# A change to a kernel

A Trainium2 kernel in raw Bass. Each change is traced through the code before it is run; then its result is given, and at the end why.

## The inputs

From the reference program:

~~~python
D_MODEL = 1024
BATCH = 1
SEQ = 512
DEPTH = 1
N_MEM = 256
GDN_HEADS = 8
GDN_DK = 128
GDN_DV = 128
GDN_KW = GDN_HEADS * GDN_DK
GDN_VW = GDN_HEADS * GDN_DV
SHORT_CONV = 4
CHUNK = 64
CONV_CH = D_MODEL
CONV_WIDTH = 31
XATTN_HEADS = 4
XATTN_HD = D_MODEL // XATTN_HEADS
D_FF = 2816
QKV_W = 2 * GDN_KW + GDN_VW
IN_SIZES = (QKV_W, GDN_VW, GDN_HEADS, GDN_HEADS, 2 * CONV_CH, 2 * D_MODEL)
IN_WIDTH = QKV_W + GDN_VW + 2 * GDN_HEADS + 2 * CONV_CH + 2 * D_MODEL
DN_ALPHA = (2 * DEPTH) ** 0.25
DN_BETA = (8 * DEPTH) ** -0.25
LN_EPS = 1e-5
RMS_EPS = 1e-6
_first_inputs = first_inputs
_narrow_inputs = first_inputs
HEAD_DIM = 64
RET_HEADS = 8
NSA_HEADS = 8
NSA_KV_HEADS = 2
NSA_GROUP = NSA_HEADS // NSA_KV_HEADS
D_RET = RET_HEADS * HEAD_DIM
D_NSA = NSA_HEADS * HEAD_DIM
D_MIX = D_RET + D_NSA
D_KV = NSA_KV_HEADS * HEAD_DIM
N_BRANCH = 3
RET_CHUNK = 128
ROPE_THETA = 10000.0
CMP_BLOCK = 32
CMP_STRIDE = 16
CMP_HIDDEN = 256
SLC_BLOCK = 64
SLC_TOPK = 16
EPS = 1e-6
def setup_inputs(seed=0):
    out = dict(first_inputs(seed))
    for name, value in second_inputs(seed + 1).items():
        if name != "x":
            out[name + "_2"] = value
    for name, value in third_inputs(seed + 2).items():
        if name != "x":
            out[name + "_3"] = value
    return out
def setup_inputs(seed=0):
    import zlib
    import numpy as np
    out = dict(_drawn_inputs(seed))
    spreads = {}
    factors = {'b_gate_3': 8.0}
    for name, (base, spread) in spreads.items():
        noise = np.random.default_rng([zlib.crc32(name.encode()), seed]).standard_normal(out[name].shape)
        drawn = base * np.exp(spread * noise) if base else spread * noise
        out[name] = __import__('jax').numpy.asarray(drawn.astype(out[name].dtype))
    for name, factor in factors.items():
        out[name] = (out[name] * factor).astype(out[name].dtype)
    return out
~~~

## The kernel

This version passes the check below. Parts that the changes do not touch are left out, as marked.

~~~python
import numpy as np
import concourse.bass as bass
from concourse import mybir
F32 = mybir.dt.float32
F32R = mybir.dt.float32r
ACT = mybir.ActivationFunctionType
ALU = mybir.AluOpType
AX = mybir.AxisListType
P = 128
T = 512
D = 1024
KC = D // P
# ... lines 13 to 15 left out
N_MEM = 256
ALPHA = 2.0 ** 0.25
LN_EPS = 1e-5
RMS_EPS = 1e-6
NEG = -1e30
GDN_HEADS = 8
GDN_DK = 128
# ... lines 23 to 27 left out
HD = 64
# ... lines 29 to 36 left out
MLA_QK = 96
# ... lines 38 to 46 left out
FIRST_TILE, TILES = {}, {}
N_TILES = 0
for _name, _n in STREAM:
    FIRST_TILE[_name], TILES[_name] = N_TILES, _n
# ... lines 51 to 68 left out
    def __init__(self, sem):
        self.sem, self.base, self.pending, self.times = sem, 0, 0, 1
    def at(self, n):
        return n + self.base
    def n(self, by=1, times=1):
        self.pending += by * times
        return by
# ... lines 76 to 79 left out
        at = (nc.sbuf_base + 63) // 64 * 64
# ... lines 81 to 83 left out
        self.raw = place("weights_raw", [P, 2, 16, P], F32, at)
        self.whi = place("weights_hi", [P, 2, 16, P], F32R, at + 2 * tile)
        self.wlo = place("weights_lo", [P, 2, 16, P], F32R, at + 4 * tile)
# ... lines 87 to 89 left out
        self.pair = place("pair_scratch", [P, 2 * KC, T], F32, at)
        at += 2 * KC * T * 4
        self.A = place("arena", [P, 56, T], F32, at)
# ... lines 93 to 105 left out
        self.ps = nc.alloc_psum_tensor("psum", [P, 8, 512], F32)
    def s(self, name):
        if name not in self.signals:
            self.signals[name] = Signal(self.nc.alloc_semaphore(name))
        return self.signals[name]
    def eps(self, value):
        return self.vec("eps", {LN_EPS: 0, RMS_EPS: 1, 1.0: 2, 64 * RMS_EPS: 3}[value])
    def mat(self, name):
        return self.mats[:, MAT[name], :]
    def vec(self, name, c=0, n=1):
        return self.vecs[:, VEC[name] + c:VEC[name] + c + n]
# ... lines 117 to 122 left out
    return FIRST_TILE[names[0]], sum(TILES[n] for n in names)
def tile_loop(eng, names, body, unroll=False, peeled=0):
    first, n = span(names)
    pairs = (n - peeled - 2) // 2
    done = peeled
# ... lines 128 to 136 left out
def stream_load(K, sp, name, between=None):
# ... lines 138 to 155 left out
def stream_split_lo(K, pool, name, after=None, ahead=False):
# ... lines 157 to 170 left out
def stream_act(K, act, name, evac=None, unroll=False, first=None, ahead=False):
# ... lines 172 to 181 left out
def stream_dve(K, dve, name, evac, unroll=False):
    tile_loop(dve, name, lambda t, g, uses, slot, times: evac(t, g, slot, times), unroll)
def three_products(K, out, whi, wlo, xhi, xlo, start, stop):
    K.nc.tensor.matmul(out, whi, xhi, start=start, stop=False)
    K.nc.tensor.matmul(out, whi, xlo, start=False, stop=False)
    return K.nc.tensor.matmul(out, wlo, xhi, start=False, stop=stop)
def stream_pe(K, pe, name, n=T, t0=0, split=False, x=None, ready="x_split", mid=None):
    xhi, xlo = x or (K.xhi, K.xlo)
    free = [K.s("bank_free_0"), K.s("bank_free_1")]
    done = [K.s("first_done"), K.s("tile_done")]
# ... lines 192 to 227 left out
    eng.wait_ge(K.s(("first_done", "tile_done")[j]).sem, g + 1)
# ... lines 229 to 249 left out
    def __init__(self, K):
        self.K = K
    def pool(self, pool):
        K = self.K
# ... lines 254 to 264 left out
    done, split = K.s("y_hi_done"), K.s("y_split")
# ... lines 266 to 270 left out
def split_chunks(K, dve, unit, n=KC, width=T, x=None, own=KC):
    s, other = K.s("x_hi_done"), K.s("x_hi_act")
# ... lines 273 to 287 left out
def cast_chunks(K, act, unit, own, width=T, x=None):
# ... lines 289 to 293 left out
def phase_ffn_in(K, name, weight=0.5, norm=None):
    nc = K.nc
    ahead = "half" if isinstance(norm, ShiftedAffine) else False
# ... lines 297 to 341 left out
    first, n = FIRST_TILE[name], TILES[name]
    whole = n - 4
    norm = ShiftNorm(K, first + n - 1, lambda eng, c: eng.wait_ge(s("sum_taken").sem, s("sum_taken").at(c + 1)),
                     K.pair[:, 0:8, :], K.pair[:, 8:12, :], 0, whole)
# ... lines 346 to 367 left out
                    last.then_inc(K.s(("first_done", "tile_done")[j]).sem, 1)
# ... lines 369 to 375 left out
                    last.then_inc(K.s(("first_done", "tile_done")[j]).sem, 1)
# ... lines 377 to 398 left out
class ShiftNorm:
    MEAN, VAR, FACTOR, EARLY = 4, 5, 7, 2
    def __init__(self, K, last, wait_chunk, squares, scratch, shift_bank, t0=0, alpha=ALPHA):
        self.K, self.last, self.wait_chunk, self.squares, self.t0, self.alpha = K, last, wait_chunk, squares, t0, alpha
        self.total, self.moved, self.total_sq, self.mean_sq = [scratch[:, i, :] for i in range(4)]
        self.shift = K.ps[:, shift_bank, :]
    def chunk(self, c):
        return self.K.A[:, c, :]
    def centre(self, c, scale):
        s = self.K.s("centred")
        self.K.nc.vector.scalar_tensor_tensor(self.chunk(c), self.shift, -2.0 / scale, self.chunk(c), ALU.mult, ALU.add).then_inc(s.sem, s.n())
# ... lines 410 to 417 left out
            dve.wait_ge(self.K.s("centred").sem, self.K.s("centred").at(c + 1))
    def dve_chunk(self, dve, c):
        K, s, v = self.K, self.K.s, self.K.nc.vector
# ... lines 421 to 430 left out
            dve.wait_ge(s("shift_ready").sem, s("shift_ready").at(1))
# ... lines 432 to 436 left out
                dve.wait_ge(s("moved_sum").sem, s("moved_sum").at(1))
            v.tensor_tensor(self.moved, self.chunk(4) if c == 5 else self.moved, self.chunk(c), ALU.add).then_inc(
                s("moved_sum").sem, s("moved_sum").n())
    def dve_last(self, dve):
        K, s, v = self.K, self.K.s, self.K.nc.vector
        mean = K.ps[:, self.MEAN, :]
        dve.wait_ge(s("mean_ready").sem, s("mean_ready").at(1))
        v.tensor_copy(self.mean_sq, mean).then_inc(s("mean_copied").sem, s("mean_copied").n())
        dve.wait_ge(s("mean_copied").sem, s("mean_copied").at(1))
        v.tensor_tensor(self.mean_sq, self.mean_sq, mean, ALU.mult).then_inc(s("mean_squared").sem, s("mean_squared").n())
        dve.wait_ge(s("var_ready").sem, s("var_ready").at(1))
        dve.wait_ge(s("mean_squared").sem, s("mean_squared").at(1))
        v.tensor_tensor(self.mean_sq, self.mean_sq, K.ps[:, self.VAR, :], ALU.subtract).then_inc(s("var_made").sem, s("var_made").n())
        for c in range(self.EARLY):
            v.tensor_tensor(self.chunk(c), self.chunk(c), mean, ALU.subtract).then_inc(s("shifted").sem, s("shifted").n())
    def pe_mid(self, pe, t):
        K, s = self.K, self.K.s
        if t == 2:
            pe.wait_ge(s("shift_sum").sem, s("shift_sum").at(3))
            K.nc.tensor.matmul(self.shift, K.mat("mean"), self.total, start=True, stop=True).then_inc(
                s("shift_ready").sem, s("shift_ready").n())
    def pe_last(self, pe):
        K, s, mm = self.K, self.K.s, self.K.nc.tensor.matmul
        mean, var = K.ps[:, self.MEAN, :], K.ps[:, self.VAR, :]
        pe.wait_ge(s("moved_sum").sem, s("moved_sum").at(2))
        mm(mean, K.mat("mean"), self.moved, start=True, stop=False)
        self.wait_centred(pe, 7)
        mm(mean, K.mat("mean"), self.chunk(7), start=False, stop=True).then_inc(s("mean_ready").sem, s("mean_ready").n())
        pe.wait_ge(s("square_sum").sem, s("square_sum").at(6))
        mm(var, K.mat("mean"), self.total_sq, start=True, stop=False)
        pe.wait_ge(s("squared").sem, s("squared").at(8))
        mm(var, K.mat("mean"), self.squares[:, 7, :], start=False, stop=True).then_inc(s("var_ready").sem, s("var_ready").n())
    def square(self, act, chunks):
        s = self.K.s
        for c in chunks:
            self.wait_centred(act, c)
            self.K.nc.scalar.activation(self.squares[:, c, :], self.chunk(c), ACT.Square).then_inc(s("squared").sem, s("squared").n())
    def act_tile(self, act, t):
        if t - self.t0 == 2:
            self.square(act, range(0, 5))
        if t - self.t0 == 3:
            self.square(act, range(5, 7))
    def act_last(self, act):
        split_hi_half(self.K, act, self.last + 2, 0)
        self.square(act, [7])
        split_hi_half(self.K, act, self.last + 2, 1)
        self.root(act)
    def root(self, act):
        K, s = self.K, self.K.s
        act.wait_ge(s("var_made").sem, s("var_made").at(1))
        K.nc.scalar.activation(K.ps[:, self.FACTOR, :], self.mean_sq, ACT.Abs_reciprocal_sqrt, bias=K.eps(LN_EPS), scale=-1.0).then_inc(
            s("root_made").sem, s("root_made").n())
# ... lines 489 to 491 left out
            pool.wait_ge(s("squared").sem, s("squared").at(c + 1))
            if c >= 2:
                pool.wait_ge(s("square_sum").sem, s("square_sum").at(c - 1))
            self.K.nc.gpsimd.tensor_tensor(self.total_sq, self.squares[:, 0, :] if c == 1 else self.total_sq, self.squares[:, c, :],
                                           ALU.add).then_inc(s("square_sum").sem, s("square_sum").n())
    def pool_tile(self, pool, t):
        if t - self.t0 == 2:
            self.add_squares(pool, range(1, 5))
        if t - self.t0 == 3:
            self.add_squares(pool, range(5, 7))
    def pool_last(self, pool):
        split_lo_half(self.K, pool, self.last + 2, 0)
def split_hi_half(K, act, g, half):
    if g >= N_TILES:
        return
    slot, rows = g % 2, slice(8 * half, 8 * half + 8)
    if not half:
        act.wait_ge(K.s(f"raw_loaded_{slot}").sem, (g // 2 + 1) * 16)
        act.wait_ge(K.s("tile_done").sem, g - 1)
    ins = K.nc.scalar.activation(K.whi[:, slot, rows, :], K.raw[:, slot, rows, :], ACT.Copy)
    if half:
        ins.then_inc(K.s("hi_ready").sem, 1)
def hi_ahead(K, act, name):
    for half in range(2):
        split_hi_half(K, act, FIRST_TILE[name] + 1, half)
# ... lines 517 to 519 left out
def split_lo_half(K, pool, g, half):
    if g >= N_TILES:
        return
    slot, rows = g % 2, slice(8 * half, 8 * half + 8)
    pool.wait_ge(K.s("hi_ready").sem, g + 1)
    ins = K.nc.gpsimd.tensor_tensor(K.wlo[:, slot, rows, :], K.raw[:, slot, rows, :], K.whi[:, slot, rows, :].bitcast(F32),
                                    ALU.subtract)
    if half:
        ins.then_inc(K.s("lo_ready").sem, 1)
class ShiftedAffine:
    def __init__(self, K, g, b, split=True, hi="x_hi_done", done="x_split"):
        self.hi, self.done = hi, done
        self.K, self.g, self.b, self.split = K, g, b, split
    def act(self, act, chunks=range(KC)):
        K, s = self.K, self.K.s
        for c in chunks:
            act.wait_ge(s("scaled").sem, s("scaled").at(c + 1))
            x, kw = K.A[:, c, :], {"bias": K.vec(self.b, c), "scale": K.vec(self.g, c)}
            if self.split:
                K.nc.scalar.activation(K.xhi[:, c, :], x, ACT.Identity, **kw).then_inc(s(self.hi).sem, s(self.hi).n())
            K.nc.scalar.activation(x, x, ACT.Identity, **kw).then_inc(s("normed").sem, s("normed").n())
    def dve(self, dve, same_block=False):
        K, s, v, early = self.K, self.K.s, self.K.nc.vector, ShiftNorm.EARLY
        if same_block:
            dve.wait_ge(s("root_made").sem, s("root_made").at(1))
        for c in range(KC):
            x = K.A[:, c, :]
            if same_block:
                dve.wait_ge(s("shifted").sem, s("shifted").at(c + 1))
            elif c >= early:
                dve.wait_ge(s("shifted").sem, s("shifted").at(c - early + 1))
            v.tensor_tensor(x, x, K.ps[:, ShiftNorm.FACTOR, :], ALU.mult).then_inc(s("scaled").sem, s("scaled").n())
            if c + early < KC:
                x = K.A[:, c + early, :]
                v.tensor_tensor(x, x, K.ps[:, ShiftNorm.MEAN, :], ALU.subtract).then_inc(s("shifted").sem, s("shifted").n())
    def pool(self, pool, chunks=range(KC)):
        K, s = self.K, self.K.s
        for c in chunks:
            pool.wait_ge(s(self.hi).sem, s(self.hi).at(c + 1))
# ... lines 559 to 610 stand in the diff
def split_lows(K, pool, first_unit, also=None):
    for c in range(KC):
        pool.wait_ge(K.s("x_hi_done").sem, K.s("x_hi_done").at(c + 1))
        if also:
            pool.wait_ge(also.sem, also.at(c + 1))
        K.nc.gpsimd.tensor_tensor(K.xlo[:, c, :], K.A[:, first_unit + c, :], K.xhi[:, c, :].bitcast(F32),
                                  ALU.subtract).then_inc(K.s("x_split").sem, K.s("x_split").n())
class Affine:
    def __init__(self, K, src, g, b, func=ACT.Identity, split=True):
        self.K, self.src, self.g, self.b, self.func, self.split = K, src, g, b, func, split
# ... lines 621 to 642 stand in the diff
            if load:
                load(sp)
            stream_load(K, sp, names, between)
# ... lines 646 to 648 left out
        def _(pool):
            if norm:
                norm.pool(pool)
# ... lines 652 to 659 stand in the diff
                beside.pe_start(pe_)
            if pe:
                pe(pe_)
            else:
                stream_pe(K, pe_, names, split=presplit is not None or norm is not None, mid=shift and shift.pe_mid)
            if pe_last:
# ... lines 666 to 673 stand in the diff
        def _(act_):
            if norm:
                norm.act(act_)
            def evac(t, g, slot, times):
                if act:
                    act(act_, t, g, slot)
                if shift:
                    shift.act_tile(act_, t)
            stream_act(K, act_, names, evac, True,
                       presplit is not None and (lambda: cast_chunks(K, act_, presplit, OWN_CASTS, width, presplit_to)), ahead)
            if shift:
# ... lines 685 to 696 stand in the diff
                norm.dve(dve_)
            if beside:
                beside.dve_first(dve_)
            if dve:
# ... lines 701 to 708 stand in the diff
def free_bank(K, j):
    s = K.s(f"bank_free_{j}")
    return s.sem, s.n()
def phase_glu(K):
# ... lines 713 to 730 left out
    def pe_last(pe):
        for i in range(NT):
            for k in range(KC):
                last = nc.tensor.matmul(K.ps[:, 6, 16 * i:16 * i + 16], K.A[:, k, P * i:P * i + P],
                                        K.small[:, 16 * k:16 * k + 16], start=k == 0, stop=k == KC - 1)
        last.then_inc(s("ab_ready").sem, s("ab_ready").n())
        pe.wait_ge(s("spilled").sem, s("spilled").at(16))
    phase_stream(K, "glu", "glu", act=act, dve=dve, pe_last=pe_last, norm=ShiftedAffine(K, "ln1_g", "ln1_b"), ahead="half")
AB, G, BETA, GC, BG, KD, EGL, T1 = 320, 384, 416, 448, 480, 512, 544, 608
NGC = T1
def phase_projections(K):
# ... lines 742 to 747 stand in the diff
        for j in range(2):
            c = 2 * t + j
            if t < 12:
                act.wait_ge(s("short_done").sem, s("short_done").at(4 * (c + 1)))
                nc.scalar.activation(head_in_pair(K, 24 + 8 * (c // 8), c % 8),
                                     tmp[:, 2 * slot + j, :].rearrange("p (q i c) -> p q i c", q=2, c=CHUNK), ACT.Silu).then_inc(
# ... lines 754 to 759 stand in the diff
                nc.scalar.activation(tmp[:, 4 + u % 4, :], K.ps[:, 2 * slot + j, :],
                                     ACT.Silu if t < 16 else ACT.Sigmoid).then_inc(
                    s("gate_ready").sem, s("gate_ready").n())
# ... lines 763 to 774 stand in the diff
        lanes, nxt = [[0, 0], [1, -15]], 2
        while lanes:
# ... lines 777 to 786 left out
    def long_conv():
        latest = {}
        for n, (c, back) in enumerate(tap_order()):
# ... lines 790 to 797 stand in the diff
            ins.then_inc(done.sem, done.n())
            latest[c] = n + 1
            yield
    def copy_conv(act, taps):
# ... lines 802 to 808 stand in the diff
    def taps_by(t):
# ... lines 810 to 815 stand in the diff
                c = 2 * t + j
                bank, acc = K.ps[:, 2 * slot + j, :], tmp[:, 2 * slot + j, :]
# ... lines 818 to 820 left out
                for tap in range(SHORT_CONV - 1, -1, -1):
                    back = SHORT_CONV - 1 - tap
                    w = K.vec("gdn_conv", 4 * c + tap)
                    if back == 0:
                        nc.vector.tensor_scalar(acc, bank, w, None, ALU.mult).then_inc(short.sem, short.n())
                    else:
                        dve.wait_ge(short.sem, short.at(4 * c + back))
                        nc.vector.scalar_tensor_tensor(acc[:, back:], bank[:, :T - back], w, acc[:, back:],
                                                       ALU.mult, ALU.add).then_inc(short.sem, short.n())
                dve.wait_ge(short.sem, short.at(4 * c + 4))
# ... lines 831 to 846 stand in the diff
        if t == 0:
            dve.wait_ge(s("reloaded").sem, s("reloaded").at(16))
        for j in range(2):
            c = 2 * t + j
            wait_bank(K, dve, g, j)
            nc.vector.scalar_tensor_tensor(K.A[:, 8 + c, :], K.ps[:, 2 * slot + j, :], K.vec("b_conv_out", c),
                                           K.A[:, c, :], ALU.add, ALU.mult).then_inc(*free_bank(K, j))
    gates = GdnGates(K)
    phase_stream(K, "conv_out", "conv_out", dve=dve, load=load, beside=gates,
                 act=lambda act, t, g, slot: gates.act_first(act) if t == 0 else None,
                 norm=Affine(K, 16, "conv_ln_g", "conv_ln_b", ACT.Silu), ahead="half")
class GdnGates:
    def __init__(self, K):
        self.K, self.by_token, self.a_in, self.b_in = K, K.ps[:, 6, 0:64], K.ps[:, 4, 0:32], K.ps[:, 4, 32:64]
    def f(self, at, n=32):
# ... lines 862 to 865 left out
        return ap.unsqueeze(2).broadcast_to([P, GDN_HEADS // 2, T // CHUNK])
    def link(self, dve, ins, n):
# ... lines 868 to 879 stand in the diff
            out = K.ps[rows, 4, 0:64].rearrange("p (x i r) -> p r x i", x=GDN_HEADS, r=2)
            for r in range(2):
                last = K.nc.tensor.matmul(out[:, r], K.mat("ident")[:, CHUNK * r:CHUNK * r + CHUNK], values[:, side],
                                          start=True, stop=True)
        last.then_inc(s("gates_turned").sem, s("gates_turned").n())
    def dve_first(self, dve):
        K, f, by_head, link, v = self.K, self.f, self.by_head, self.link, self.K.nc.vector
        s = K.s
        dve.wait_ge(s("gates_turned").sem, s("gates_turned").at(1))
        link(dve, v.tensor_tensor(by_head(f(T1)), by_head(self.a_in), self.per_head(K.vec("dt_bias", 0, 4)), ALU.add), 1)
# ... lines 890 to 892 left out
        link(dve, v.scalar_tensor_tensor(f(T1), f(T1), 0.0, f(T1 + 64), ALU.max, ALU.add), 4)
# ... lines 894 to 896 left out
    def dve_last(self, dve):
        K, f, link, v = self.K, self.f, self.link, self.K.nc.vector
        s = K.s
        dve.wait_ge(s("gates_pe").sem, s("gates_pe").at(1))
        link(dve, v.tensor_copy(f(GC), K.ps[:, 5, 0:32]), 7)
        link(dve, v.tensor_tensor(f(KD), K.ps[:, 5, 32:64], f(GC), ALU.subtract), 8)
        dve.wait_ge(s("gates_act").sem, s("gates_act").at(5))
        link(dve, v.tensor_tensor(f(BG), f(BG), f(BETA), ALU.mult), 9)
        link(dve, v.tensor_scalar(f(NGC), f(GC), -1.0, None, ALU.mult), 10)
    def act_first(self, act):
        K, f, a = self.K, self.f, self.K.nc.scalar
        done, dve_done = K.s("gates_act"), K.s("gates_dve")
        act.wait_ge(dve_done.sem, dve_done.at(3))
        a.activation(f(T1 + 32), f(T1 + 32), ACT.Exp).then_inc(done.sem, done.n())
        act.wait_ge(done.sem, done.at(1))
        a.activation(f(T1 + 64), f(T1 + 32), ACT.Ln, bias=K.eps(1.0)).then_inc(done.sem, done.n())
        a.activation(f(T1 + 96, 4), K.vec("a_log", 0, 4), ACT.Exp).then_inc(done.sem, done.n())
        a.activation(f(BETA), self.b_in, ACT.Sigmoid).then_inc(done.sem, done.n())
    def act_last(self, act):
        K, f, a = self.K, self.f, self.K.nc.scalar
        done, dve_done = K.s("gates_act"), K.s("gates_dve")
        act.wait_ge(dve_done.sem, dve_done.at(7))
        a.activation(f(BG), f(GC), ACT.Exp).then_inc(done.sem, done.n())
        act.wait_ge(dve_done.sem, dve_done.at(8))
        a.activation(f(KD), f(KD), ACT.Exp).then_inc(done.sem, done.n())
    def pe_last(self, pe):
        K = self.K
        pe.wait_ge(K.s("gates_dve").sem, K.s("gates_dve").at(6))
        K.nc.tensor.matmul(K.ps[:, 5, 0:32], K.mat("chunk_tri"), self.f(G), start=True, stop=True)
        K.nc.tensor.matmul(K.ps[:, 5, 32:64], K.mat("chunk_ones"), self.f(G), start=True, stop=True).then_inc(
            K.s("gates_pe").sem, K.s("gates_pe").n())
def phase_head_norm(K, label, items, scratch, eps=RMS_EPS, after=None, store=False, source=None):
# ... lines 929 to 933 left out
    with nc.Block() as block:
        @block.scalar
        def _(act):
            def square(i):
                if i >= 2:
                    act.wait_ge(s("norm_sum").sem, s("norm_sum").at(i - 1))
                nc.scalar.activation(sq[:, i % 2, :], taken(i), ACT.Square).then_inc(
                    s("norm_sq").sem, s("norm_sq").n())
            square(0)
            for i in range(n):
# ... lines 944 to 948 left out
                nc.scalar.activation(rstd[:, i % 2, :], K.ps[:, i % 4, :], ACT.Abs_reciprocal_sqrt,
                                     bias=K.eps(eps(i) if callable(eps) else eps)).then_inc(s("norm_rstd").sem, s("norm_rstd").n())
# ... lines 951 to 989 left out
def phase_gdn_matrices(K):
    nc, s = K.nc, K.s
    A, W = K.A, K.pair
# ... lines 993 to 996 left out
    with nc.Block() as block:
# ... lines 998 to 1053 left out
        def _(pe):
# ... lines 1055 to 1059 left out
            def sums(h):
# ... lines 1061 to 1094 left out
    A, W = K.A, K.pair
# ... lines 1096 to 1163 left out
    A, W = K.A, K.pair
# ... lines 1165 to 1219 left out
    A, W = K.A, K.pair
# ... lines 1221 to 1230 left out
        at = P * (items[x][0] % NT) + CHUNK * side
# ... lines 1232 to 1373 left out
    def pe(pe):
        stream_pe(K, pe, "gdn_out", split=True)
        stream_pe(K, pe, "mix_out", t0=4, split=True, x=y, ready="y_split", mid=shift.pe_mid)
        pe.wait_ge(s("mem_split").sem, s("mem_split").at(KC))
        stream_pe(K, pe, "xk", n=N_MEM, t0=8, x=memory, mid=lambda eng, t: shift.pe_last(eng) if t == 0 else None)
        stream_pe_tokens(K, pe, "xv", 2, t0=12, x=memory)
        stream_pe(K, pe, "xq", t0=16, split=True, ready="q_split")
# ... lines 1381 to 1660 left out
PMAX, PSUMS, PRSUM = 728, 736, 744
# ... lines 1662 to 1664 left out
    def __init__(self, K, name, slots, take_half, gate_half=None, gate_after=2, next_name=None):
        self.next_name = next_name
        self.K, self.name, self.take_half, self.gate_half = K, name, take_half, gate_half
        self.first, self.halves = FIRST_TILE[name], 2 * TILES[name]
        self.slots = slots
        assert len(slots) == self.STEPS * self.halves
        self.taken_at = {f: slots[self.STEPS * f + self.STEPS - 1][0] for f in range(self.halves)}
        self.gated_at = {f: x + gate_after for f, x in self.taken_at.items()}
# ... lines 1673 to 1695 left out
    def take(self, act, x):
        K, s = self.K, self.K.s
        for f in range(self.halves):
            if self.taken_at[f] != x:
                continue
            g = self.first + f // 2
            wait_bank(K, act, g, f % 2)
            self.take_half(act, f, K.ps[:, self.BANK, :]).then_inc(s("fill_taken").sem, s("fill_taken").n())
            if f % 2 == 0:
                split_hi(K, act, g + 1, (g + 1) // 2 + 1, (g + 1) % 2, 1)
            elif f == self.halves - 1 and self.next_name:
                hi_ahead(K, act, self.next_name)
# ... lines 1708 to 1714 left out
def phase_attention_pairs(K, label, pairs, p_unit, pt_unit, load=None, fill=None, x_back=False, whole_units=None):
# ... lines 1716 to 1767 left out
    with nc.Block() as block:
# ... lines 1769 to 1855 left out
        def _(dve):
# ... lines 1857 to 1877 left out
            def after(x):
                i, step = items[x][1], s("att_dve")
                dve.wait_ge(s("att_exp").sem, s("att_exp").at(x + 1))
                if is_whole(x):
# ... lines 1882 to 1888 left out
                    pair = r.rearrange("p (s i) -> p s i", s=2)
# ... lines 1890 to 1906 left out
            def evacuate(c):
                dve.wait_ge(s("att_pv").sem, s("att_pv").at(products(ends[c])))
                out, bank = A[:, pairs[c]["out"], :], K.ps[:, out_bank(c), :]
# ... lines 1910 to 1931 left out
        def _(act):
            def exponential(x):
# ... lines 1934 to 1942 left out
                for side in range(2):
                    last = nc.scalar.activation(prob(x)[:, side, :w], K.ps[:, b + side, :w], ACT.Exp,
                                                bias=cols(PMAX, x)[:, side:side + 1],
# ... lines 1946 to 1996 left out
def phase_mla_norms(K):
    nc, s = K.nc, K.s
    sq = K.pair
    with nc.Block() as block:
# ... lines 2001 to 2005 left out
        def _(act):
            for c in range(3):
                nc.scalar.activation(sq[:, c, :], K.A[:, 20 + c, :], ACT.Square).then_inc(s("squared").sem, s("squared").n())
            for i in range(2):
                act.wait_ge(s("var_ready").sem, s("var_ready").at(i + 1))
                nc.scalar.activation(sq[:, 3 + i, :], K.ps[:, 4 + i, :], ACT.Abs_reciprocal_sqrt,
                                     bias=K.eps(RMS_EPS)).then_inc(s("rstd_ready").sem, s("rstd_ready").n())
# ... lines 2013 to 2028 left out
def phase_rope(K, label, chunks, matrix, cos, sin, scratch, load=None, rows=P, copies=None):
# ... lines 2030 to 2033 left out
    with nc.Block() as block:
# ... lines 2035 to 2039 left out
        def _(pe):
            for x, c in enumerate(chunks):
                if x >= 2:
                    pe.wait_ge(s("rope_sin").sem, s("rope_sin").at(x - 1))
                nc.tensor.matmul(K.ps[:rows, x % 2, :], K.mat(matrix)[:rows, :rows], A[:rows, c, :], start=True, stop=True).then_inc(
# ... lines 2045 to 2054 left out
        def _(dve):
# ... lines 2056 to 2058 left out
            for x, c in enumerate(chunks):
# ... lines 2060 to 2064 left out
                nc.vector.tensor_tensor(A[:rows, c, :], W[:rows, x % 2, :], W[:rows, 2 + x % 2, :], ALU.add).then_inc(
# ... lines 2066 to 2072 left out
def phase_norm_2(K):
    nc, s = K.nc, K.s
    with nc.Block() as block:
# ... lines 2076 to 2079 left out
        def _(act):
            ShiftedAffine(K, "ln4_g", "ln4_b", split=False).act(act)
            for c in range(KC):
# ... lines 2083 to 2089 stand in the diff
                pe.wait_ge(s("squared").sem, s("squared").at(c + 1))
                last = nc.tensor.matmul(K.ps[:, 5, :], K.mat("mean"), K.pair[:, c, :], start=c == 0, stop=c == KC - 1)
            last.then_inc(s("var_ready").sem, s("var_ready").n())
    K.end_block()
class Rms2:
    def __init__(self, K):
        self.K = K
    def act(self, act):
        K, s = self.K, self.K.s
        for c in range(KC):
            act.wait_ge(s("scaled").sem, s("scaled").at(c + 1))
            K.nc.scalar.activation(K.xhi[:, c, :], K.A[:, 8 + c, :], ACT.Copy).then_inc(s("x_hi_done").sem, s("x_hi_done").n())
    def dve(self, dve):
# ... lines 2103 to 2109 stand in the diff
def phase_in_2(K):
    nc, s = K.nc, K.s
    A = K.A
    names = ["rqk_2", "rv_2", "mid_2", "v_2"]
    def pe(pe):
        stream_pe(K, pe, "rqk_2", split=True)
        stream_pe_tokens(K, pe, "rv_2", t0=4)
        stream_pe(K, pe, "mid_2", t0=6)
        stream_pe_tokens(K, pe, "v_2", t0=10)
        for i in range(NT):
            for k in range(KC):
                last = nc.tensor.matmul(K.ps[:, 6, 24 * i:24 * i + 24], A[:, 8 + k, P * i:P * i + P],
                                        K.small[:, 128 + 24 * k:152 + 24 * k], start=k == 0, stop=k == KC - 1)
        last.then_inc(s("gl_ready").sem, s("gl_ready").n())
    def act(act, t, g, slot):
        for j in range(2):
            wait_bank(K, act, g, j)
            bank = K.ps[:, 2 * slot + j, :]
            scale = 1.0
            if t in (4, 5):
                out = A[:, 24 + 2 * j:26 + 2 * j, 256 * (t - 4):256 * (t - 4) + 256]
                bank = bank.rearrange("p (b n) -> p b n", n=256)
            elif t == 10:
                out = A[:, 44 + j, :]
            else:
                c = 2 * t + j
                out = A[:, 16 + c if t < 4 else 20 + c if t < 8 else 24 + c, :]
                if t in (2, 3):
                    scale = HD ** -0.5
            nc.scalar.activation(out, bank, ACT.Copy, scale=scale).then_inc(*free_bank(K, j))
    def dve(dve, t, g, slot):
        if t == 10:
            dve.wait_ge(s("gl_ready").sem, s("gl_ready").at(1))
            nc.vector.tensor_tensor(K.small[:, GATE:GATE + 96].rearrange("p (i c) -> p i c", c=24),
                                    K.ps[:, 6, 0:96].rearrange("p (i c) -> p i c", c=24),
                                    K.vec("b_gate_2", 0, 24).unsqueeze(1).broadcast_to([P, NT, 24]),
# ... lines 2146 to 2162 left out
def phase_compress(K):
# ... lines 2164 to 2177 left out
    with nc.Block() as block:
# ... lines 2179 to 2183 left out
        def _(dve):
            nc.vector.memset(A[:, 46:48, :], 0.0).then_inc(s("cmp_zero").sem, s("cmp_zero").n())
            dve.wait_ge(s("cmp_zero").sem, s("cmp_zero").at(1))
            for x in range(8):
# ... lines 2188 to 2190 left out
                for g in range(2):
                    rows = slice(HD * g, HD * g + HD)
                    src = A[rows, 40 + kind, l0:l0 + 1]
# ... lines 2194 to 2208 left out
        def _(act):
# ... lines 2210 to 2217 left out
            nc.scalar.activation(W[:, 3, 0:N_CMP], K.ps[:, 7, 0:N_CMP], ACT.Abs_reciprocal_sqrt,
                                 bias=K.eps(RMS_EPS)).then_inc(s("cmp_rstd").sem, s("cmp_rstd").n())
# ... lines 2220 to 2470 left out
    def pe(pe):
        stream_pe(K, pe, "out_2", split=True, x=mixed)
        stream_pe(K, pe, "qk_3", t0=4, split=True, ready="y_split")
        stream_pe_tokens(K, pe, "v_3", t0=8)
        stream_pe(K, pe, "rest_3", t0=10)
# ... lines 2476 to 2641 left out
def kernel(**inputs):
# ... lines 2643 to 2698 left out
    dram = {k: nc.dram_tensor("in_" + k, v.shape, F32, kind="ExternalInput").ap() for k, v in arrays.items()}
    dram["out"] = nc.dram_tensor("out_t", (P, KC, T), F32, kind="ExternalOutput").ap()
    dram["keep_x"] = nc.dram_tensor("keep_x", (P, KC, T), F32, kind="Internal").ap()
    dram["keep_yc"] = nc.dram_tensor("keep_yc", (P, KC, T), F32, kind="Internal").ap()
    dram["keep_gates"] = nc.dram_tensor("keep_gates", (24, P, T), F32, kind="Internal").ap()
# ... lines 2704 to 2707 left out
~~~

## The check

Each version is built for the chip and then run in the instruction-level simulator with its race detector on. The run must end, and the outputs must be finite and agree with the reference within bounds. A version can fail by a data race, a semaphore race, a deadlock, NaN or inf, wrong values, a read of memory that it has not written, or a refusal by the build. The simulator fills memory that was never written with NaN and refuses most reads of bytes that still belong to an earlier tile. The race detector takes semaphore waits and drains, with what follows from them, as order. Queue order serves between TensorE's matmuls and transposes, except in the row-tile case below; on another engine it does not order a compute instruction's write after an earlier compute instruction's read, whatever the distance. It also counts as data races, when nothing orders them, two engines on one PSUM bank and 32-partition quadrant, reads included; two matmuls from different row tiles of one tiling mode into one bank and quadrant; and two Pool instructions in which different Q7 cores both read or both write the same 16 partitions, the cores being counted from each operand's start partition. A wait on an engine's compute instruction covers its earlier compute instructions. Most reads of SBUF or PSUM bytes last written under another tensor's name are refused, padding included.

## Change 1, to the kernel above

~~~diff
--- before.py
+++ after.py
@@ -559,52 +559,133 @@
             pool.wait_ge(s("normed").sem, s("normed").at(c + 1))
             K.nc.gpsimd.tensor_tensor(K.xlo[:, c, :], K.A[:, c, :], K.xhi[:, c, :].bitcast(F32), ALU.subtract).then_inc(
                 s(self.done).sem, s(self.done).n())
-class LayerNorm:
-    FACTOR = 7
-    def __init__(self, K, src, wait_chunk, scratch, mean_bank=4, var_bank=5, banks_free=None):
-        self.banks_free = banks_free
-        self.K, self.src, self.mean_bank, self.var_bank = K, src, mean_bank, var_bank
-        self.wait_chunk = wait_chunk
-        self.sums = scratch
-    def stats_pool(self, pool):
+class ConvNorm:
+    MEAN, VAR, SHIFT, FACTOR = 4, 5, 6, 7
+    EARLY = 2
+    AFTER = 4
+    def __init__(self, K):
+        self.K = K
+        self.shift, self.moved, self.total_sq, self.mean_sq = [K.A[:, i, :] for i in (1, 2, 3, 4)]
+    def kept(self, c):
+        return self.K.A[:, 16 + c, :]
+    def square_of(self, c):
+        return self.K.A[:, 8 + c, :]
+    def wait_chunk(self, eng, c):
         s = self.K.s
-        for p in range(KC // 2):
-            for c in (2 * p, 2 * p + 1):
-                self.wait_chunk(pool, c)
-            self.K.nc.gpsimd.tensor_tensor(self.sums[:, p, :], self.K.A[:, self.src + 2 * p, :],
-                                           self.K.A[:, self.src + 2 * p + 1, :], ALU.add).then_inc(
-                s("pair_summed").sem, s("pair_summed").n())
-        split_lo_half(self.K, pool, FIRST_TILE["conv_out"] + 1, 0)
-    def stats_pe(self, pe):
+        name = "centred" if c < self.AFTER else "long_kept"
+        eng.wait_ge(s(name).sem, s(name).at(c + 1))
+    def pe_mid(self, pe, t):
+        K, s, mm = self.K, self.K.s, self.K.nc.tensor.matmul
+        if not isinstance(t, int):
+            return
+        if t == 10:
+            pe.wait_ge(s("ab_copied").sem, s("ab_copied").at(1))
+            pe.wait_ge(s("long_kept").sem, s("long_kept").at(1))
+            mm(K.ps[:, self.SHIFT, :], K.mat("mean"), self.kept(0), start=True, stop=True).then_inc(
+                s("shift_ready").sem, s("shift_ready").n())
+        if t == 23:
+            pe.wait_ge(s("moved_sum").sem, s("moved_sum").at(6))
+            pe.wait_ge(s("squared").sem, s("squared").at(7))
+            mm(K.ps[:, self.MEAN, :], K.mat("mean"), self.moved, start=True, stop=False)
+            pe.wait_ge(s("long_kept").sem, s("long_kept").at(8))
+            mm(K.ps[:, self.MEAN, :], K.mat("mean"), self.kept(7), start=False, stop=True).then_inc(
+                s("mean_ready").sem, s("mean_ready").n())
+            pe.wait_ge(s("squared").sem, s("squared").at(8))
+            pe.wait_ge(s("square_sum").sem, s("square_sum").at(6))
+            mm(K.ps[:, self.VAR, :], K.mat("mean"), self.total_sq, start=True, stop=False)
+            mm(K.ps[:, self.VAR, :], K.mat("mean"), self.square_of(7), start=False, stop=True).then_inc(
+                s("var_ready").sem, s("var_ready").n())
+    def pe_last(self, pe):
+        pass
+    def keep_shift(self, act):
         K, s = self.K, self.K.s
-        if self.banks_free:
-            self.banks_free(pe)
-        for p in range(KC // 2):
-            pe.wait_ge(s("pair_summed").sem, s("pair_summed").at(p + 1))
-            last = K.nc.tensor.matmul(K.ps[:, self.mean_bank, :], K.mat("mean"), self.sums[:, p, :],
-                                      start=p == 0, stop=p == KC // 2 - 1)
-        last.then_inc(s("mean_ready").sem, s("mean_ready").n())
+        act.wait_ge(s("shift_ready").sem, s("shift_ready").at(1))
+        K.nc.scalar.activation(self.shift, K.ps[:, self.SHIFT, :], ACT.Copy, scale=float(KC)).then_inc(
+            s("shift_kept").sem, s("shift_kept").n())
+        K.nc.scalar.activation(K.ps[:, self.SHIFT, :], K.ps[:, self.SHIFT, :], ACT.Copy, scale=float(KC)).then_inc(
+            s("shift_kept").sem, s("shift_kept").n())
+    def square(self, act, c):
+        s = self.K.s
+        act.wait_ge(s("centred").sem, s("centred").at(c + 1))
+        self.K.nc.scalar.activation(self.square_of(c), self.kept(c), ACT.Square).then_inc(s("squared").sem, s("squared").n())
+    def act_chunk(self, act, c, bank):
+        K, s = self.K, self.K.s
+        if c < self.AFTER:
+            K.nc.scalar.activation(self.kept(c), bank, ACT.Copy).then_inc(s("long_kept").sem, s("long_kept").n())
+        else:
+            K.nc.scalar.activation(self.kept(c), bank, ACT.Identity, bias=K.vec("conv_b", c)).then_inc(
+                s("long_kept").sem, s("long_kept").n())
+            K.nc.scalar.activation(self.square_of(c), bank, ACT.Square, bias=K.vec("conv_b", c)).then_inc(
+                s("squared").sem, s("squared").n())
+    def act_tile(self, act, t):
+        if t == 11:
+            self.keep_shift(act)
+        for c in {14: (0, 1), 16: (2,), 17: (3,)}.get(t, ()):
+            self.square(act, c)
+    def act_gate(self, act):
+        K, s = self.K, self.K.s
+        g = FIRST_TILE["conv_out"] + 1
+        act.wait_ge(s(f"raw_loaded_{g % 2}").sem, (g // 2 + 1) * 16)
+        act.wait_ge(s("first_done").sem, g - 1)
+        K.nc.scalar.activation(K.whi[:, g % 2, 0:8, :], K.raw[:, g % 2, 0:8, :], ACT.Copy).then_inc(
+            s("half_hi").sem, s("half_hi").n())
+        act.wait_ge(s("var_made").sem, s("var_made").at(1))
+        K.nc.scalar.activation(K.ps[:, self.FACTOR, :], self.mean_sq, ACT.Abs_reciprocal_sqrt, bias=K.eps(LN_EPS), scale=-1.0).then_inc(
+            s("root_made").sem, s("root_made").n())
+    def act_last(self, act):
+        pass
+    def centre(self, pool, c):
+        s = self.K.s
+        pool.wait_ge(s("shift_kept").sem, s("shift_kept").at(1))
+        pool.wait_ge(s("long_kept").sem, s("long_kept").at(c + 1))
+        self.K.nc.gpsimd.tensor_tensor(self.kept(c), self.kept(c), self.shift, ALU.subtract).then_inc(s("centred").sem, s("centred").n())
+    def add(self, pool, total, first, other, signal, c):
+        s = self.K.s(signal)
+        if c > 1:
+            pool.wait_ge(s.sem, s.at(c - 1))
+        self.K.nc.gpsimd.tensor_tensor(total, first if c == 1 else total, other, ALU.add).then_inc(s.sem, s.n())
+    def add_chunk(self, pool, c):
+        if c == 1:
+            self.wait_chunk(pool, 0)
+        self.wait_chunk(pool, c)
+        self.add(pool, self.moved, self.kept(0), self.kept(c), "moved_sum", c)
+    def add_square(self, pool, c):
+        pool.wait_ge(self.K.s("squared").sem, self.K.s("squared").at(c + 1))
+        self.add(pool, self.total_sq, self.square_of(0), self.square_of(c), "square_sum", c)
+    def pool_tile(self, pool, t):
+        K, s = self.K, self.K.s
+        for c in {12: (0, 1), 14: (2,), 16: (3,)}.get(t, ()):
+            self.centre(pool, c)
+        for c in {14: (1,), 15: (2,), 17: (3,), 18: (4,), 20: (5,), 22: (6,)}.get(t, ()):
+            self.add_chunk(pool, c)
+        for c in {15: (1,), 17: (2,), 18: (3,), 19: (4,), 21: (5,), 22: (6,)}.get(t, ()):
+            self.add_square(pool, c)
+        if t == 23:
+            g = FIRST_TILE["conv_out"] + 1
+            pool.wait_ge(s("half_hi").sem, s("half_hi").at(1))
+            K.nc.gpsimd.tensor_tensor(K.wlo[:, g % 2, 0:8, :], K.raw[:, g % 2, 0:8, :], K.whi[:, g % 2, 0:8, :].bitcast(F32),
+                                      ALU.subtract)
+    def pool_last(self, pool):
+        pass
+    def dve_gate(self, dve):
+        K, s, v = self.K, self.K.s, self.K.nc.vector
+        mean = K.ps[:, self.MEAN, :]
+        dve.wait_ge(s("mean_ready").sem, s("mean_ready").at(1))
+        v.tensor_copy(self.mean_sq, mean).then_inc(s("mean_copied").sem, s("mean_copied").n())
+        dve.wait_ge(s("mean_copied").sem, s("mean_copied").at(1))
+        v.tensor_tensor(self.mean_sq, self.mean_sq, mean, ALU.mult).then_inc(s("mean_squared").sem, s("mean_squared").n())
+        dve.wait_ge(s("var_ready").sem, s("var_ready").at(1))
+        dve.wait_ge(s("mean_squared").sem, s("mean_squared").at(1))
+        v.tensor_tensor(self.mean_sq, self.mean_sq, K.ps[:, self.VAR, :], ALU.subtract).then_inc(s("var_made").sem, s("var_made").n())
         for c in range(KC):
-            pe.wait_ge(s("squared").sem, s("squared").at(c + 1))
-            last = K.nc.tensor.matmul(K.ps[:, self.var_bank, :], K.mat("mean"), K.pair[:, c, :], start=c == 0,
-                                      stop=c == KC - 1)
-        last.then_inc(s("var_ready").sem, s("var_ready").n())
-    def stats_act(self, act):
-        K, s = self.K, self.K.s
-        for c in range(KC):
-            act.wait_ge(s("centred").sem, s("centred").at(c + 1))
-            K.nc.scalar.activation(K.pair[:, c, :], K.A[:, self.src + c, :], ACT.Square).then_inc(
-                s("squared").sem, s("squared").n())
-        hi_ahead(K, act, "conv_out")
-        act.wait_ge(s("var_ready").sem, s("var_ready").at(1))
-        K.nc.scalar.activation(K.ps[:, self.FACTOR, :], K.ps[:, self.var_bank, :], ACT.Abs_reciprocal_sqrt,
-                               bias=K.eps(LN_EPS))
-    def stats_dve(self, dve):
-        K, s = self.K, self.K.s
-        dve.wait_ge(s("mean_ready").sem, s("mean_ready").at(1))
-        for c in range(KC):
-            K.nc.vector.tensor_tensor(K.A[:, self.src + c, :], K.A[:, self.src + c, :], K.ps[:, self.mean_bank, :],
-                                      ALU.subtract).then_inc(s("centred").sem, s("centred").n())
+            if c == self.EARLY:
+                dve.wait_ge(s("root_made").sem, s("root_made").at(1))
+                dve.wait_ge(s("shifted").sem, s("shifted").at(self.EARLY))
+                for e in range(self.EARLY):
+                    v.tensor_tensor(self.kept(e), self.kept(e), K.ps[:, self.FACTOR, :], ALU.mult)
+            v.tensor_tensor(self.kept(c), self.kept(c), mean, ALU.subtract).then_inc(s("shifted").sem, s("shifted").n())
+    def dve_last(self, dve):
+        pass
 def split_one(K, dve, c, unit, ready, n):
     dve.wait_ge(ready.sem, ready.at(n))
     K.nc.vector.tensor_copy(K.xhi[:, c, :], K.A[:, unit, :]).then_inc(K.s("x_hi_done").sem, K.s("x_hi_done").n())
@@ -621,22 +702,25 @@
     def act(self, act):
         K, s = self.K, self.K.s
         for c in range(KC):
-            act.wait_ge(s("scaled").sem, s("scaled").at(c + 1))
+            if c >= ConvNorm.EARLY:
+                act.wait_ge(s("scaled").sem, s("scaled").at(c + 1 - ConvNorm.EARLY))
             x = K.A[:, self.src + c, :]
             K.nc.scalar.activation(K.xhi[:, c, :], x, self.func, bias=K.vec(self.b, c), scale=K.vec(self.g, c)).then_inc(
                 s("x_hi_done").sem, s("x_hi_done").n())
             K.nc.scalar.activation(x, x, self.func, bias=K.vec(self.b, c), scale=K.vec(self.g, c)).then_inc(
                 s("normed").sem, s("normed").n())
+            if c == 3:
+                split_hi_half(K, act, FIRST_TILE["conv_out"] + 1, 1)
     def dve(self, dve):
         K, s = self.K, self.K.s
-        for c in range(KC):
+        for c in range(ConvNorm.EARLY, KC):
             x = K.A[:, self.src + c, :]
-            K.nc.vector.tensor_tensor(x, x, K.ps[:, LayerNorm.FACTOR, :], ALU.mult).then_inc(s("scaled").sem, s("scaled").n())
+            K.nc.vector.tensor_tensor(x, x, K.ps[:, ConvNorm.FACTOR, :], ALU.mult).then_inc(s("scaled").sem, s("scaled").n())
     def pool(self, pool):
         split_lows(self.K, pool, self.src, self.K.s("normed"))
 OWN_CASTS = 2
 def phase_stream(K, label, names, pe=None, act=None, dve=None, load=None, load_next=None, pe_last=None, presplit=None, presplit_to=None, width=T,
-                 norm=None, stats=None, beside=None, shift=None, ahead=False, between=None):
+                 norm=None, beside=None, shift=None, ahead=False, between=None):
     with K.nc.Block() as block:
         @block.sync
         def _(sp):
@@ -652,8 +736,6 @@
             stream_split_lo(K, pool, names, shift and shift.pool_tile, ahead)
             if shift:
                 shift.pool_last(pool)
-            if stats:
-                stats.stats_pool(pool)
         @block.tensor
         def _(pe_):
             if beside:
@@ -666,8 +748,6 @@
                 pe_last(pe_)
             if beside:
                 beside.pe_last(pe_)
-            if stats:
-                stats.stats_pe(pe_)
             if shift:
                 shift.pe_last(pe_)
         @block.scalar
@@ -685,12 +765,8 @@
                 shift.act_last(act_)
             if beside:
                 beside.act_last(act_)
-            if stats:
-                stats.stats_act(act_)
         @block.vector
         def _(dve_):
-            if beside:
-                beside.dve_start(dve_)
             if presplit is not None:
                 split_chunks(K, dve_, presplit, width=width, x=presplit_to, own=OWN_CASTS)
             if norm:
@@ -701,8 +777,6 @@
                 stream_dve(K, dve_, names, lambda t, g, slot, times: dve(dve_, t, g, slot), True)
             if beside:
                 beside.dve_last(dve_)
-            if stats:
-                stats.stats_dve(dve_)
             if shift:
                 shift.dve_last(dve_)
     K.end_block()
@@ -742,6 +816,10 @@
     nc, s = K.nc, K.s
     tmp = K.A[:, 48:56, :]
     names = ["qkv", "z", "gates"]
+    norm = ConvNorm(K)
+    def pe(pe):
+        stream_pe(K, pe, "qkv", mid=norm.pe_mid)
+        stream_pe(K, pe, ["z", "gates"], t0=12, mid=lambda pe, t: norm.pe_mid(pe, t + 12))
     def act(act, t, g, slot):
         if t >= 1:
             copy_conv(act, taps_by(t - 1))
@@ -754,6 +832,8 @@
                     s("qkv_ready").sem, s("qkv_ready").n())
             else:
                 u = c - 24
+                if c == 47:
+                    norm.act_gate(act)
                 wait_bank(K, act, g, j)
                 if u >= 4:
                     act.wait_ge(s(f"spilled_{u % 4}").sem, s(f"spilled_{u % 4}").at(16 * (u // 4)))
@@ -763,12 +843,8 @@
                 act.wait_ge(s("gate_ready").sem, s("gate_ready").at(u + 1))
                 act.dma_start(K.dram["keep_gates"][u], tmp[:, 4 + u % 4, :]).then_inc(
                     s(f"spilled_{u % 4}").sem, s(f"spilled_{u % 4}").n(16))
-        if t == 23:
-            copy_conv(act, len(order))
-            for r in range(4):
-                act.wait_ge(s(f"spilled_{r}").sem, s(f"spilled_{r}").at(16 * 6))
     LANES = 3
-    done, copied = s("long_done"), s("long_copied")
+    done, kept, squared = s("long_done"), s("long_kept"), s("squared")
     def accumulator(c):
         return K.ps[:, (4, 5, 7)[c % LANES], :]
     def tap_order():
@@ -790,8 +866,14 @@
             w, acc = K.vec("conv_w", 8 * (CONV_WIDTH - 1 - back) + c), accumulator(c)
             if back == 0:
                 if c >= LANES:
-                    nc.vector.wait_ge(copied.sem, copied.at(c - LANES + 1))
-                ins = nc.vector.tensor_scalar(acc, K.A[:, 8 + c, :], w, K.vec("conv_b", c), ALU.mult, ALU.add)
+                    nc.vector.wait_ge(kept.sem, kept.at(c - LANES + 1))
+                if c >= LANES + norm.AFTER:
+                    nc.vector.wait_ge(squared.sem, squared.at(c - LANES + 1))
+                if c < norm.AFTER:
+                    ins = nc.vector.tensor_scalar(acc, K.A[:, 8 + c, :], w, K.vec("conv_b", c), ALU.mult, ALU.add)
+                else:
+                    nc.vector.wait_ge(s("shift_kept").sem, s("shift_kept").at(2))
+                    ins = nc.vector.scalar_tensor_tensor(acc, K.A[:, 8 + c, :], w, K.ps[:, norm.SHIFT, :], ALU.mult, ALU.subtract)
             else:
                 nc.vector.wait_ge(done.sem, done.at(latest[c]))
                 ins = nc.vector.scalar_tensor_tensor(acc[:, back:], K.A[:, 8 + c, :T - back], w, acc[:, back:], ALU.mult, ALU.add)
@@ -802,7 +884,7 @@
         while copy_conv.next < KC and order.index((copy_conv.next, CONV_WIDTH - 1)) < taps:
             c = copy_conv.next
             act.wait_ge(done.sem, done.at(order.index((c, CONV_WIDTH - 1)) + 1))
-            nc.scalar.activation(K.A[:, 16 + c, :], accumulator(c), ACT.Copy).then_inc(copied.sem, copied.n())
+            norm.act_chunk(act, c, accumulator(c))
             copy_conv.next += 1
     copy_conv.next = 0
     order = list(tap_order())
@@ -810,6 +892,8 @@
         return sum(7 if u < 12 else 16 for u in range(t + 1))
     conv = long_conv()
     def dve(dve, t, g, slot):
+        if t == 0:
+            GdnGates(K).take(dve)
         if t < 12:
             short = s("short_done")
             for j in range(2):
@@ -831,16 +915,18 @@
                 nc.vector.nop().then_inc(*free_bank(K, j))
         else:
             for j in range(2):
+                if t == 23 and j == 1:
+                    norm.dve_gate(dve)
                 dve.wait_ge(s("gate_ready").sem, s("gate_ready").at(2 * t + j - 23))
                 nc.vector.nop().then_inc(*free_bank(K, j))
         for _ in range(7 if t < 12 else 16):
             next(conv, None)
-    phase_stream(K, "projections", names, act=act, dve=dve, stats=LayerNorm(
-        K, 16, lambda eng, c: eng.wait_ge(copied.sem, copied.at(c + 1)),
-        K.A[:, 8:12, :], banks_free=lambda pe: pe.wait_ge(copied.sem, copied.at(KC))))
+    phase_stream(K, "projections", names, pe=pe, act=act, dve=dve, shift=norm)
 def phase_conv_out(K):
     nc, s = K.nc, K.s
     def load(sp):
+        for r in range(4):
+            sp.wait_ge(s(f"spilled_{r}").sem, s(f"spilled_{r}").at(0))
         sp.dma_start(K.A[:, 0:8, :], K.dram["keep_gates"][16:24].rearrange("c p n -> p c n")).then_inc(
             s("reloaded").sem, s("reloaded").n(16))
     def dve(dve, t, g, slot):
@@ -868,12 +954,12 @@
         step = self.K.s("gates_dve")
         ins.then_inc(step.sem, step.n())
         dve.wait_ge(step.sem, step.at(n))
-    def dve_start(self, dve):
+    def take(self, dve):
         K = self.K
         K.nc.vector.tensor_copy(self.f(AB, 64), self.by_token).then_inc(K.s("ab_copied").sem, K.s("ab_copied").n())
     def pe_start(self, pe):
         K, s = self.K, self.K.s
-        pe.wait_ge(s("ab_copied").sem, s("ab_copied").at(1))
+        pe.wait_ge(s("ab_copied").sem, s("ab_copied").at(0))
         values = self.f(AB, 64).rearrange("p (i x s) -> p s x i", x=GDN_HEADS, s=2)
         for side in range(2):
             rows = slice(CHUNK * side, CHUNK * side + CHUNK)
@@ -2083,7 +2169,7 @@
                 act.wait_ge(s("normed").sem, s("normed").at(c + 1))
                 nc.scalar.activation(K.pair[:, c, :], K.A[:, c, :], ACT.Square).then_inc(s("squared").sem, s("squared").n())
             act.wait_ge(s("var_ready").sem, s("var_ready").at(1))
-            nc.scalar.activation(K.ps[:, LayerNorm.FACTOR, :], K.ps[:, 5, :], ACT.Abs_reciprocal_sqrt, bias=K.eps(RMS_EPS))
+            nc.scalar.activation(K.ps[:, ShiftNorm.FACTOR, :], K.ps[:, 5, :], ACT.Abs_reciprocal_sqrt, bias=K.eps(RMS_EPS))
         @block.tensor
         def _(pe):
             for c in range(KC):
@@ -2103,7 +2189,7 @@
         K, s = self.K, self.K.s
         for c in range(KC):
             K.nc.vector.scalar_tensor_tensor(K.A[:, 8 + c, :], K.A[:, c, :], K.vec("norm_2", c),
-                                             K.ps[:, LayerNorm.FACTOR, :], ALU.mult, ALU.mult).then_inc(
+                                             K.ps[:, ShiftNorm.FACTOR, :], ALU.mult, ALU.mult).then_inc(
                 s("scaled").sem, s("scaled").n())
     def pool(self, pool):
         split_lows(self.K, pool, 8)
~~~

### Trace

1. The hunks, in order.
- `LayerNorm` becomes `ConvNorm`: scratch A[1..4], squares A[8+c], kept chunks A[16+c], banks 4 to 7; signals `shift_ready`, `shift_kept`, `long_kept`, `centred`, `moved_sum`, `square_sum`, `squared`, `half_hi`, `root_made`.
- `Affine`: ACT skips the `scaled` wait for c<2, DVE scales only c=2..7, and `split_hi_half(.., 1)` follows c=3.
- `phase_stream` loses `stats` and `dve_start`.
- Projections: own `pe`, `act_gate` at c==47, a new first tap for c>=4, and `shift=norm`.
- `conv_out` load gains `spilled_*` waits with `at(0)`.
- `take` moves to DVE t==0; `pe_start` waits `at(0)`.
- FACTOR is renamed, still 7.

2. Tap timetable. The generator's inner lines are left out. With `lanes = [[0, 0], [1, -15]]`, a natural reading gives last-tap indices 45, 76, 107, 138, 169, 200, 231, 247. `taps_by` gives 49 at t=6, 77 at 10, 84 at 11, 116 at 13, 148 at 15, 180 at 17, 212 at 19, 244 at 21, 260 at 22. ACT copies up to `taps_by(t - 1)`, so chunks 0..7 are kept at t=7, 11, 14, 16, 18, 20, 22, 23. The removed final `copy_conv(act, len(order))` is not missed, since 260 exceeds 248.

3. Is `squared` incremented in chunk order? Chunks 0 and 1 are squared at t=14, 2 at 16, 3 at 17, then 4 at 18, 5 at 20, 6 at 22, 7 at 23. All increments are ACT's, so `at(c + 1)` means chunk c.

4. Shift. PE at t=10 waits `ab_copied` (DVE t=0) and `long_kept` 1 (ACT t=7), then writes bank 6. The copy of the gates left bank 6 first. ACT at t=11 waits `shift_ready` and writes A[1] and bank 6, scaled by 8. If `mean` holds 1/1024, as the name and use suggest, that is chunk 0's mean over 128 channels. PE's read of kept(0) ends before `shift_ready`, and Pool's in-place `centre` waits `shift_kept`, so that pair is ordered.

5. Do the two ACT instructions in `keep_shift` race? The first reads bank 6, the second rewrites bank 6 in place, with no wait between. Queue order is stated not to order a write after an earlier read outside TensorE. `ShiftedAffine.act` has this shape exactly (read x into xhi, then `activation(x, x, ...)`), and so does `Affine.act`; both run in the passing version under the same detector. The Trainium skill's ScalarE page speaks of back-to-back overlap but not of this pair; its PSUM page calls the ScalarE queue strict FIFO. The second instruction also reads each element before writing it. The remaining doubt is small but real.

6. DVE first taps. Chunk 4 starts at index 109, in t=13. It waits `kept.at(2)` (ACT t=11) and `shift_kept` 2 (t=11). Chunk 5 starts at 140 in t=15 and waits kept 3 (t=14). Chunk 6 starts at 171 in t=17 and waits kept 4 (t=16). Chunk 7 starts at 202 in t=19, waits kept 5 and `squared.at(5)`, both from ACT t=18. Bank 5 was read twice for chunk 4, and that second wait covers the second read. Chunk 6 reuses bank 4 from chunk 3, which was read only by the Copy. Operands are SBUF, scalar and one PSUM input, which is legal on VectorE.

7. Are squares written over live conv input? `square_of(c)` is A[8+c], read by chunk c's taps. ACT waited for the last tap before keeping the chunk, and direct squares follow that wait; early squares also wait `centred`, itself behind `long_kept`. Closed.

8. Pool. t=12 centres 0 and 1 after `shift_kept` and `long_kept` 2; t=14 centres 2; t=16 centres 3. ACT's square(2) at t=16 needs `centred` 3 from Pool t=14, and square(3) at t=17 needs `centred` 4 from Pool t=16. `add` waits its own previous increment before rewriting a total. At t=22 `add_chunk(6)` and `add_square(6)` wait `long_kept` 7 and `squared` 7, issued at the start of ACT t=22. All operands are SBUF.

9. Could Pool tile bodies be rolled, so that t==12 is never matched? The lines of `stream_split_lo` are left out, so this stays open. `pe_mid` is the method guarded by `isinstance(t, int)`, and its hits, local 10 and 11, are the two tiles that `(n - peeled - 2) // 2` leaves for the tail. ACT is unrolled explicitly.

10. t=23 on PE. `moved_sum` 6 and `squared` 7 free bank 4 from chunk 6. `long_kept` 8 supplies kept(7). `squared` 8 frees bank 5 from chunk 7 before VAR starts. Both waits come from ACT's `copy_conv` at the start of t=23, before ACT waits on a bank of that tile, so the position of `mid` within the tile creates no cycle.

11. Gate handshake. DVE at j=1 waits `mean_ready` and `var_ready`, then increments `var_made`. ACT in `act_gate`, before `wait_bank` for c=47, waits `var_made` and makes the root in bank 7, whose last user was chunk 5. DVE waits `root_made` at c==2. DVE had passed j=0 with `gate_ready` 23 from c=46. No cycle. In-place subtracts follow `var_ready`, which stands behind ACT's squares, and `mean_ready`, which stands behind Pool's sums. The two early scalings wait `shifted` 2. Their results are read in the next block, as the removed unsignalled FACTOR write was.

12. Weight half. g is FIRST+1, the slot of tile 23. `first_done` at g-1 counts tile 23's first half. If rows 0:8 are that half (the layout line is left out), whi and wlo rows are free; Pool's old low split of tile 23 came before PE used wlo. `raw_loaded` guards the data. Could the load wait on a Pool stuck in `pool_tile(23)`? In `ShiftNorm.pool_tile`, the last tile's body waits for ACT's squares after that tile's evacuation, so the tile's low split precedes the callback. Half 1 is split at c==3 with the single `hi_ready` increment; Pool's low second half follows it.

13. Arithmetic. Chunks 0..3 are conv + bias - shift. Chunks 4..7 start as `x*w - SHIFT`, and ACT adds bias for both value and square. `mean_sq` ends as mean² - E[x²], and scale -1 with eps yields the reciprocal root. Eight chunks are scaled once: two in the gate, six in `Affine.dve`. ACT's `scaled` index c-1 is right for c>=2.

14. Scratch A[1..4]. The normed x was spilled, with PE waiting `spilled` in the glu block, and `conv_out` overwrites A[0:8]. Every scratch unit is written before it is read: shift by ACT, moved and total_sq at c==1 without reading themselves, mean_sq by `tensor_copy`.

15. `at(0)` returns `base`. If `end_block` folds `pending` into it (body left out, though per-phase `at(1)` relies on this), `spilled_r` waits for six transfers of 16 and `ab_copied` for the take. The reload of `keep_gates[16:24]` therefore follows the spills. `LayerNorm` has no use left in the printed lines.

16. Weighing. No printed line yields a certain fault. The riskiest new access is the in-place rewrite of bank 6 with its use by DVE, closed for DVE by `shift_kept.at(2)`. Behind it come the early overwrite of whi rows 0:8, closed by `first_done` at g-1, and the unseen unrolling on Pool. The forecast is a pass, with a race or deadlock as the residual risk.

Verdict before the run: it passes the check (chance of passing: 77 in 100).

### Result

The version passed the check. It also gave the right result on a Trainium2 chip.

## Why change 1 passed

A near version failed with a data race:

~~~text
PsumBankConflict: PSUM bank conflict (core 0): PE WRITE(psum) and the earlier Activation READ(psum) both use PSUM bank 4, partitions 0-31, and nothing orders them: the earlier instruction is Activation instruction #202 and engine PE is only synchronized with Activation instructions through #201.
Prior Instruction I-2702 : ACT Activation out=[dt.float32@arena_55_set+7168:[[28672, 128], [1, 512]]] in=[dt.float32@psum_set+2048:[[4096, 128], [1, 512]], dt.float32@vecs_66_set+415:[[608, 128], [1, 1]], 1, 0] func=ActivationFunctionType.Square  update:S[squared]++1
[cut]
~~~

From that version to this one:

~~~diff
--- before.py
+++ after.py
@@ -586,4 +586,5 @@
         if t == 23:
             pe.wait_ge(s("moved_sum").sem, s("moved_sum").at(6))
+            pe.wait_ge(s("squared").sem, s("squared").at(7))
             mm(K.ps[:, self.MEAN, :], K.mat("mean"), self.moved, start=True, stop=False)
             pe.wait_ge(s("long_kept").sem, s("long_kept").at(8))
~~~

The easiest break was bank 4 at t == 23. `accumulator(6)` picks `(4, 5, 7)[0]`, bank 4, which is also `MEAN`. For c >= 4, `act_chunk` reads that bank twice: an Identity into `kept(c)`, counted in `long_kept`, then a Square into `square_of(c)`, counted in `squared`.

`moved_sum` 6 rests on Pool's wait for `long_kept` 7, so it covers only the first read. The line that covers the second is `pe.wait_ge(s("squared").sem, s("squared").at(7))`, placed before the matmul that writes `MEAN`.

The near version lacks only that line. Its message names a PE write and an Activation Square on bank 4: the input offset 2048 is 4 x 512, and the output `arena` offset 7168 is 14 x 512, which is A[14], `square_of(6)`. PE was synchronized "only" through #201, while the Square is #202, the very next Activation instruction, likely straight after the Identity.

The deciding rule is in the check and the message: two engines on one bank and quadrant need an order, reads included. The PSUM page of the Trainium skill says such a collision also raises an error on the chip. The chip run of the passing version was right; the near version on a chip is not run.

The trace in hindsight. The forecast was right. Step 10 decided it: "`moved_sum` 6 and `squared` 7 free bank 4 from chunk 6" names both readers and the wait that the near version lacked. Step 2 guessed the left-out tap order, step 9 left Pool's unrolling open, step 12 assumed the weight layout and step 15 the body of `end_block`. The pass settles for the simulator the bank 6 rewrite of step 5 and the absence of a deadlock; the correct values bear out what steps 9 and 15 needed.

To carry over. When a change adds a second read of a PSUM accumulator with its own semaphore, check that each later writer of that bank on another engine waits for the last read; a sum built from the first read's output covers only that first read.
